# A change to a kernel

A Trainium2 kernel in Tile. Each change is traced through the code before it is run; then its result is given, and at the end why.

## The inputs

From the reference program:

~~~python
D_MODEL = 1024
BATCH = 1
SEQ = 1024
DEPTH = 2
N_MIXERS = 2
HEAD_DIM = 64
MIX_HEADS = 12
MEM_HEADS = 4
MIX_WIDTH = MIX_HEADS * HEAD_DIM
MEM_WIDTH = MEM_HEADS * HEAD_DIM
MEM_TOKENS = 256
MLA_Q_RANK = 384
MLA_KV_RANK = 256
MLA_NOPE_DIM = 64
MLA_ROPE_DIM = 32
MLA_V_DIM = 64
MLA_QK_DIM = MLA_NOPE_DIM + MLA_ROPE_DIM
ROPE_BASE = 10000.0
Q_BLOCK = 128
RWKV_DECAY_RANK = 64
RWKV_A_RANK = 64
RWKV_GATE_RANK = 160
RWKV_GN_EPS = 64e-5
D_FF = 4 * D_MODEL
LN_EPS = 1e-5
RMS_EPS = 1e-6
ALPHA = (2.0 * DEPTH) ** 0.25
BETA = (8.0 * DEPTH) ** -0.25
N_MLA_LAYERS = (DEPTH + 1) // 2
N_RWKV_LAYERS = DEPTH // 2
MLA_IN_COLS = MLA_Q_RANK + MLA_KV_RANK + MLA_ROPE_DIM + MEM_WIDTH
RWKV_TM_COLS = 3 * MIX_WIDTH + RWKV_DECAY_RANK + RWKV_A_RANK + RWKV_GATE_RANK
RWKV_IN_COLS = RWKV_TM_COLS + MEM_WIDTH
kernel_name = "mla_rwkv7_interleaved_deepnorm_memory"
~~~

The reference program's inputs, by name, type and shape:

~~~text
x: float32 [1, 1024, 1024]
mem: float32 [1, 256, 1024]
positions: int32 [1, 1024]
mem_ln_g: float32 [1024]
mem_ln_b: float32 [1024]
w_mem_kv: float32 [1024, 512]
mla_w_in: float32 [1, 1024, 928]
mla_q_norm: float32 [1, 384]
mla_w_q_up: float32 [1, 384, 1152]
mla_kv_norm: float32 [1, 256]
mla_w_kv_up: float32 [1, 256, 1536]
rwkv_w_in: float32 [1, 1024, 2848]
rwkv_mu: float32 [1, 2592]
rwkv_w0: float32 [1, 768]
rwkv_w2: float32 [1, 64, 768]
rwkv_a0: float32 [1, 768]
rwkv_a2: float32 [1, 64, 768]
rwkv_g2: float32 [1, 160, 768]
rwkv_k_k: float32 [1, 768]
rwkv_k_a: float32 [1, 768]
rwkv_r_k: float32 [1, 12, 64]
rwkv_gn_g: float32 [1, 768]
rwkv_gn_b: float32 [1, 768]
w_out: float32 [2, 1024, 1024]
ln1_g: float32 [2, 1024]
ln1_b: float32 [2, 1024]
w_ff1: float32 [2, 1024, 4096]
w_ff2: float32 [2, 4096, 1024]
ln2_g: float32 [2, 1024]
ln2_b: float32 [2, 1024]
~~~

## The kernel

This version passes the check below. Parts that the changes do not touch are left out, as marked.

~~~python
import math
from contextlib import ExitStack
import numpy as np
import concourse.bass as bass
import concourse.tile as tile
from concourse import mybir
from concourse._compat import with_exitstack
F32 = mybir.dt.float32
F32R = mybir.dt.float32r
BF16 = mybir.dt.bfloat16
I32 = mybir.dt.int32
AF = mybir.ActivationFunctionType
ALU = mybir.AluOpType
AX = mybir.AxisListType
PSUM = bass.MemoryType.PSUM
DRAM = bass.MemoryType.DRAM
P = 128
T = 1024
D = 1024
KT = D // P
H = 512
NPAIR = 6
# ... lines 23 to 29 stand in the diff
QK_SCALE = 96.0 ** -0.5
MEM_SCALE = 64.0 ** -0.5
TWO_PI = 2.0 * math.pi
_COLS = {}
_n = 0
for _name, _w in [("qn", 3), ("kvn", 2), ("mu", 21), ("w0", 6), ("a0", 6), ("kk", 6), ("ka", 6),
                  ("rk", 6), ("gng", 12), ("gnb", 12), ("invf", 1), ("memg", 8), ("memb", 8),
                  ("lng", 24), ("lnb", 24)]:
    _COLS[_name] = _n
    _n += _w
NCOL = _n
def f32(ap):
    return ap.bitcast(F32)
class Halves:
    def __init__(self, *t):
        self.t = t
    def __getitem__(self, i):
# ... lines 47 to 51 left out
class Trunk:
    def __init__(self, ctx, tc, a, out):
        self.ctx, self.tc, self.nc, self.a, self.out = ctx, tc, tc.nc, a, out
        nc = self.nc
        pool = lambda name, bufs=1, **k: ctx.enter_context(tc.tile_pool(name=name, bufs=bufs, reuse_waits="tile", **k))
# ... lines 57 to 65 left out
        self.dp = ctx.enter_context(tc.tile_pool(name="scratch", bufs=1, space=DRAM))
# ... lines 67 to 71 left out
        self.ident = self.cst[:, 0:P]
        self.ones = self.cst[:, P : 2 * P]
        self.new_x()
    def pad(self, pool, n):
        pool.tile([P, n // 4], F32, name="pad", bufs=1)
    def x_tile(self, part, j, dt=F32R):
        return self.xp.tile([P, 4, T], dt, name=f"X{part}{j}", tag=f"X{part}{j}")
# ... lines 79 to 83 left out
    def load_split(self, src, shape, pool=None):
        nc = self.nc
        raw = self.raw()
        n = int(np.prod(shape))
        rv = raw[:, :n]
        if len(shape) == 2:
            rv = rv.rearrange("p (a b) -> p a b", a=shape[0])
        nc.sync.dma_start(rv, src)
        hi, lo = self.split_pair(pool)
        self.split(hi[:, :n], lo[:, :n], raw[:, :n])
        if len(shape) == 2:
            r = lambda t: t[:, :n].rearrange("p (a b) -> p a b", a=shape[0])
            return r(hi), r(lo)
        return hi[:, :n], lo[:, :n]
# ... lines 98 to 102 left out
    def more_weights(self, stack, name):
        wx = stack.enter_context(self.tc.tile_pool(name=name, bufs=2, reuse_waits="tile"))
        wy = stack.enter_context(self.tc.tile_pool(name=name + "r", bufs=1, reuse_waits="tile"))
# ... lines 106 to 112 left out
    def split(self, hi, lo, src):
        h = self.nc.scalar.copy(hi, src)
# ... lines 115 to 141 left out
    def last_layernorm(self, r, g, b, dst, st):
        nc = self.nc
        y, t = self.row_scale(r, st)
        for i, (c, q) in enumerate(((slice(0, H), nc.sync), (slice(H, D), nc.scalar))):
# ... lines 146 to 148 left out
    def row_scale(self, r, st=None):
        nc, sm = self.nc, self.sm
        small = lambda name: sm.tile([P, 2], F32, name=f"ln2_{name}", bufs=2)[:, 0:1]
        mv = sm.tile([P, 2, 2], F32, name="ln2_mv", bufs=2)[:, 0, :]
        halves = range(2 if st is None else 1)
        st = sm.tile([P, 2, 2, 6], F32, name="ln2_st", bufs=2)[:, 0] if st is None else st
# ... lines 155 to 167 left out
    def normalise2(self, r):
        nc, sm = self.nc, self.sm
        small = lambda name: sm.tile([P, 2], F32, name=f"ln2_{name}", bufs=2)
        st = sm.tile([P, 2, 2, 6], F32, name="ln2_st", bufs=2)
        mv = sm.tile([P, 2, 2], F32, name="ln2_mv", bufs=2)
# ... lines 173 to 189 left out
    def columns(self, r, q, psp, x, n, pin=lambda i: i, between=None):
        nc = self.nc
        for jj in range(2):
            ps = psp.tile([P, 2, 2 * P], F32, name="ps_tr", tag="tr")
            for j in range(2):
                k = 4 * q + 2 * jj + j
                for i in range(2):
                    pin(nc.tensor.transpose(ps[:, j, i * P : (i + 1) * P], r[:, i, k * P : (k + 1) * P], self.ident))
# ... lines 198 to 202 left out
    def to_T(self, r, tt, psp, n, pin=lambda i: i, between=None):
        cs = slice(tt * P, (tt + 2) * P)
# ... lines 205 to 208 left out
    def load_rows(self, pool, i, tag):
        t = pool.tile([P, D], F32, name=tag, tag=tag)
        self.nc.sync.dma_start(t, self.a["rows"][i : i + 1, :].broadcast_to([P, D]))
        return t
    def memory(self, mp, psum, mk, mv):
# ... lines 214 to 222 left out
        for t in range(2):
            self.normalise(mt[:, t, :])
            for q in range(2):
                ps = psum(("pt", "o")[q])
                for j in range(4):
                    nc.tensor.transpose(ps[:, j * P : (j + 1) * P], mt[:, t, (4 * q + j) * P : (4 * q + j + 1) * P], self.ident)
# ... lines 229 to 231 left out
                ks, ts_ = slice(4 * q, 4 * q + 4), slice(t * P, (t + 1) * P)
# ... lines 233 to 236 left out
        for u in range(4):
            wh, wl = self.load_split(a["w_mem_kv"].rearrange("(k p) f -> p k f", p=P)[:, 2 * u : 2 * u + 2, :], (2, 512))
            for kk in range(2):
                k = 2 * u + kk
                for m in range(2):
                    ms = slice(m * P, (m + 1) * P)
                    self.mm3(pk[m][:, :NM], wh[:, kk, ms], wl[:, kk, ms], mh[:, k, :], ml[:, k, :], k == 0, k == KT - 1)
                    self.mm3(pv[m][:, :NM], mh[:, k, ms], ml[:, k, ms], wh[:, kk, NM:], wl[:, kk, NM:], k == 0, k == KT - 1)
        for m in range(2):
            nc.scalar.copy(mk[0:64, 2 * m, :], pk[m][0:64, :NM])
            nc.scalar.copy(mk[64:P, 2 * m + 1, :], pk[m][64:P, :NM])
# ... lines 248 to 289 left out
    def fetch_o(self, kt, to=None, cs=slice(0, T)):
        to = kt if to is None else to
        raw = self.raw()[:, cs]
        self.nc.sync.dma_start(raw, self.o_d[kt * P : (kt + 1) * P, cs])
        self.split(self.Xh[:, to, cs], self.Xl[:, to, cs], raw)
    def rope_table(self, tb, pool):
        nc, a = self.nc, self.a
        R, C, S = slice(64, P), slice(64, 96), slice(96, P)
# ... lines 298 to 308 left out
        c2 = round((TWO_PI - c1) * 2.0 ** 21) / 2.0 ** 21
        c3 = TWO_PI - c1 - c2
# ... lines 311 to 319 left out
    def mla(self):
        nc, a, sm = self.nc, self.a, self.sm
        self.o_d = self.dp.tile([D, T], F32, name="o_d0")
        with ExitStack() as so:
            pool = lambda st, name, bufs=1, **k: st.enter_context(self.tc.tile_pool(name=f"at_{name}", bufs=bufs, reuse_waits="tile", **k))
# ... lines 325 to 333 left out
            with ExitStack() as s:
                self.more_weights(s, "wx_at")
                ip = pool(s, "in")
                tp = pool(s, "t", 2)
# ... lines 338 to 348 left out
                cmp_ = ip.tile([P, P], F32, name="cmp")
# ... lines 350 to 353 left out
                def sumsq(ps, h, off):
                    sq = tp.tile([P, H], F32, name="sq", tag="sq")
# ... lines 356 to 455 left out
            with ExitStack() as s:
                kp = pool(s, "k")
# ... lines 458 to 573 left out
    def rwkv(self, rows_src):
        nc, a, sm = self.nc, self.a, self.sm
        res_src = rows_src
        NC = QT // CH
# ... lines 578 to 582 left out
        with ExitStack() as so:
            pool = lambda st, name, bufs=1, **k: st.enter_context(self.tc.tile_pool(name=f"rw_{name}", bufs=bufs, reuse_waits="tile", **k))
# ... lines 585 to 598 left out
            def in_proj(w, h):
                hs = slice(h * H, (h + 1) * H)
                psms.append(psms.pop(0))
# ... lines 602 to 605 left out
            def shifted(ps, m, h, out, pr=None):
                pm = shp.tile([P, H], F32, name="pm", bufs=1)
                if pr is None:
                    pr = shp.tile([P, H + 1], F32, name="pr", bufs=2)
                    nc.scalar.copy(pr[:, 1:], ps)
                if h == 0:
                    nc.gpsimd.memset(pr[:, 0:1], 0.0)
                    carry[m] = sm.tile([P, 1], F32, name="carry", tag="carry", bufs=8)
# ... lines 614 to 618 left out
            def weights(m, pool=None):
                return self.load_split(w_in[:, :, m * P : (m + 1) * P], (8, P), pool)
            def project():
# ... lines 622 to 629 left out
                for m in range(2):
                    w = weights(3 + m)
                    for h in range(2):
                        t = rp.tile([P, H], F32, name="rkv_st")
                        nc.scalar.copy(t, in_proj(w, h))
# ... lines 635 to 638 left out
            def first_out():
                R = self.R = Halves(self.x_tile("h", 1, F32), self.x_tile("l", 1, F32))
                self.Xh, self.Xl = Halves(self.x_tile("h", 0)), Halves(self.x_tile("l", 0))
                for ks in ((0, 1), (2, 3)):
                    for k in ks:
                        self.fetch_o(k)
                    wo = [self.load_split(a["w_out"][1, k * P : (k + 1) * P, :], (1024,)) for k in ks]
                    for tt in range(KT):
                        if ks[0] == 0:
                            nc.sync.dma_start(R[:, tt, :], res_src[tt * P : (tt + 1) * P, :])
                        for nh in range(2):
                            self.out_part(psm, R, tt, nh, ks, wo, ks[0] == 0)
                            yield 1
                self.fetch_o(6, 0)
                self.fetch_o(7, 1)
            def remember():
# ... lines 655 to 663 left out
                def soft(n):
# ... lines 665 to 671 left out
                    nc.scalar.copy(pe, ps)
                    mx = sm.tile([P, 2], F32, name="mmx")
                    l = sm.tile([P, 2], F32, name="ml")
                    nc.vector.tensor_reduce(mx, pe, axis=AX.X, op=ALU.max)
# ... lines 676 to 679 left out
                    nc.vector.tensor_mul(pe, pe, l[:, :, None].broadcast_to([P, 2, NM]))
                def weigh(n):
# ... lines 682 to 684 left out
                    for j in range(4):
                        nc.tensor.transpose(pT[:, j, :], pe[:, j // 2, (j % 2) * P : (j % 2 + 1) * P], self.ident)
                    nc.scalar.copy(pt.rearrange("p a b -> p (a b)"), pT.rearrange("p a b -> p (a b)"))
# ... lines 688 to 692 left out
                    nc.scalar.copy(st[:, i * P : (i + 1) * P], po)
# ... lines 694 to 703 left out
            def fill(n):
                for _ in range(n):
                    if next(pieces, 0) == 0:
                        break
            with ExitStack() as s:
                ip = pool(s, "lora")
                tp = pool(s, "lt", 3)
                psms.append(pool(s, "psm2", 2, space=PSUM))
                psms.append(psms[-1])
# ... lines 713 to 716 left out
                full = lambda name, bufs=1: tp.tile([P, H], F32, name=name, bufs=bufs)
# ... lines 718 to 723 left out
                for i in range(2):
                    nc.sync.dma_start(gb[i], a["rows"][2 + i : 3 + i, :].broadcast_to([P, D]))
                def affine(t):
                    x = af.tile([P, D], F32, name="affx", tag="affx", bufs=2)
# ... lines 728 to 732 left out
                def low_rank():
                    with ExitStack() as st:
                        for ins in self.anchors:
                            st.enter_context(self.tc.issue_after(ins))
                        for i in (0, 1, 3):
                            w = Ws[i]
                            for g in range(0, P, 64 if i < 3 else 32):
                                e = g + (64 if i < 3 else 32)
                                if (g // (e - g)) % 2 == 0:
                                    nc.scalar.copy(w[g:e, :], wl[g:e, i, :])
                                else:
                                    nc.scalar.copy(wt[g:e, :], wl[g:e, i, :])
                                    nc.vector.tensor_sub(w[g:e, :], wl[g:e, i, :], f32(wt[g:e, :]))
                        self.split(Ws[2], Ws[4], wl[:, 2, :])
                for h, m in ((h, m) for h in range(2) for m in range(3)):
                    if h and m == 0:
                        low_rank()
                    hs = slice(h * H, (h + 1) * H)
# ... lines 751 to 758 left out
                    if m == 0:
                        for c, R, fn in (("w", slice(0, 64), AF.Tanh), ("a", slice(64, P), AF.Copy)):
# ... lines 761 to 768 left out
                    else:
# ... lines 770 to 772 left out
                        xt = tp.tile([P, H], F32R, name="xt", bufs=1)
                        nc.scalar.copy(Xg[0:64, hs], x2[0:64, :])
                        nc.scalar.copy(xt[64:P, :], x2[64:P, :])
                        nc.vector.tensor_sub(Xg[64:P, hs], x2[64:P, :], f32(xt[64:P, :]))
                for p in range(NPAIR):
                    pc = slice(p * P, (p + 1) * P)
                    for h in range(2):
                        hs = slice(h * H, (h + 1) * H)
                        for j, bias in enumerate(("w0", "a0", None)):
                            ps = psl.tile([P, H], F32, name="ps_l", tag="l")
                            st = tp.tile([P, H], F32, name="l_st", tag="l_st")
# ... lines 784 to 797 left out
                fill(12)
                psms[:] = [psm]
            with ExitStack() as s:
                kp = pool(s, "k")
                lp = pool(s, "ld", 2)
                tp = pool(s, "t")
                up = pool(s, "u", 2)
                psg = pool(s, "psg", 2, space=PSUM)
                psi = pool(s, "psi", 2, space=PSUM)
                psq = pool(s, "psq", 1, space=PSUM)
                psx = pool(s, "psx", 1, space=PSUM)
                A, B = slice(0, 64), slice(64, P)
                HD = ((A, 0), (B, 1))
                cm = kp.tile([P, 8, P], F32, name="cm")
                nc.sync.dma_start(cm.rearrange("p a b -> p (a b)"), a["consts"][:, 1664:2688])
                MM, blk = (cm[:, i, :] for i in (0, 2))
                M1, M2 = cm[:, 1, 0:CH], cm[:, 1, CH:P]
                selk = cm[:, 4:8, :]
                hsel = kp.tile([P, 2], F32, name="hsel")
                nc.sync.dma_start(hsel, a["consts"][:, 2688:2690])
                rm = kp.tile([P, QT], F32, name="rm")
                nc.vector.memset(rm, 1.0)
                nc.vector.memset(rm.rearrange("p (c t) -> p c t", t=CH)[:, :, 0:1], 0.0)
                cmp_ = kp.tile([P, P], F32, name="cmpk")
# ... lines 822 to 836 stand in the diff
                def prepare(n):
                    d = DU[n] = {}
                    gr, q = n // 4, n % 4
# ... lines 840 to 853 stand in the diff
                        nc.sync.dma_start(t, rkv_d[pa + u].rearrange("(j i) t -> i j t", i=P)[:, :, gs])
                        ld.append(t)
                        t = lp.tile([P, 2, QT], F32, name="sga")
                        nc.sync.dma_start(t, lo_d[pa + u].rearrange("(j i) t -> i j t", i=P)[:, 0:2, gs])
                        sa.append(t)
                    pk = psx.tile([P, 8], F32, name="ps_ss", tag="x")
                    for u in range(2):
                        sq = t1("sq")
                        nc.scalar.activation(sq, ld[u][:, 1, :], AF.Square, scale=self.col("kk", pa + u))
                        for t in range(2):
                            c = 4 * u + 2 * t
                            nc.tensor.matmul(pk[:, c : c + 2], sq[:, t * P : (t + 1) * P], hsel, start=True, stop=True)
                    ss = sm.tile([P, 8], F32, name="ss")
                    nc.vector.tensor_scalar(ss, pk, 1e-24, None, op0=ALU.max)
                    rs = self.rsqrt(ss, 8, "kk")
                    nc.vector.tensor_copy(cmp_[:, 0:8], rs)
                    pT = psx.tile([P, P], F32, name="ps_kT", tag="x")
                    nc.tensor.transpose(pT, cmp_, self.ident)
                    cT = tp.tile([P, P], F32, name="kT")
                    nc.scalar.copy(cT, pT)
                    pb = psx.tile([P, 2, QT], F32, name="ps_kb", tag="x")
                    for u in range(2):
                        for t in range(2):
                            nc.tensor.matmul(pb[:, u, t * P : (t + 1) * P], selk[:, 2 * u + t, :], cT, start=True, stop=True)
                    d["kk"] = []
                    for u in range(2):
                        kk = t1("kk", 2)
# ... lines 881 to 891 stand in the diff
                            nc.tensor.transpose(pv[:, u, t, :], ld[u][:, 2, t * P : (t + 1) * P], self.ident)
                    ev = W.rearrange("p u (w two) h i -> p u w two h i", two=2)
# ... lines 894 to 904 stand in the diff
                    nc.gpsimd.memset(pt[:, :, 0:1], 1.0)
                    nc.scalar.activation(pt[:, :, 1:], c3(L), AF.Exp, scale=-DECAY_C)
                    pi = t1("pi")
                    nc.scalar.activation(pi, L, AF.Exp, scale=DECAY_C)
# ... lines 909 to 951 stand in the diff
                    for t in range(1, 15):
                        w = 15 - t
                        tmp = up.tile([64, 56], F32, name="xtmp", bufs=1)[:, : t * w].rearrange("p (s w) -> p s w", s=t)
                        nc.gpsimd.tensor_mul(tmp, nb[:, t : t + 1, t + 1 :].broadcast_to([64, t, w]), xb[:, 0:t, t : t + 1].broadcast_to([64, t, w]))
                        nc.gpsimd.tensor_add(xb[:, 0:t, t + 1 :], xb[:, 0:t, t + 1 :], tmp)
# ... lines 957 to 962 stand in the diff
                    f2 = lambda t: t.rearrange("p c t -> p (c t)")
                    for M in (M1, M2):
                        for u in range(2):
                            XT = up.tile([P, NC, CH], F32, name="XT", bufs=1)
                            nc.vector.transpose(f2(XT), f2(X[:, u]))
                            pq = psi.tile([P, NC, CH], F32, name="ps_q", tag="i")
                            for c in range(NC):
                                for R, hd in HD:
                                    nc.tensor.matmul(pq[R, c, :], N[R, u, c, :], XT[R, c, :], start=True, stop=True)
                            Q = up.tile([P, NC, CH], F32, name="Q")
                            nc.vector.tensor_mul(Q, pq, M[:, None, :].broadcast_to([P, NC, CH]))
                            px = psi.tile([P, NC, CH], F32, name="ps_x", tag="i")
                            for c in range(NC):
                                for R, hd in HD:
                                    nc.tensor.matmul(px[R, c, :], Q[R, c, :], X[R, u, c, :], start=True, stop=True)
# ... lines 978 to 984 stand in the diff
                    U2 = range(2)
                    yq = psq.tile([P, 2, NC, CH], F32, name="ps_y", tag="y")
                    first = []
                    def tail(c):
                        for u in U2:
                            for R, hd in HD:
                                mm(yq[R, u, c, :], Rm[R, u, c, :], W[R, u, c, hd, :], start=False, stop=True, skip_group_check=True)
                    anchors.clear()
                    for c in range(NC):
                        more = c < NC - 1 or nW is not None
                        qt = psq.tile([P, 2, 3, CH], F32, name="ps_q", tag="q")
                        with ExitStack() as order:
                            for i, (u, R, hd) in enumerate((u, R, hd) for u in U2 for R, hd in HD):
                                m = mm(qt[R, u, 0, :], ark[:, u, c, hd, 0:64], W[:, u, c, hd, :], start=i < 2, stop=True, skip_group_check=True)
                                if i == 0:
                                    anchors.append(m.ins)
                                if i < 2:
                                    order.enter_context(self.tc.issue_after(m.ins))
                            if more:
                                for u in U2:
                                    for R, hd in HD:
                                        mm(qt[R, u, 2, :], self.ident[:, 64 * hd : 64 * hd + 64], W[:, u, c, hd, :], start=False, stop=False, skip_group_check=True)
                        Rs = up.tile([P, 2, CH], F32, name="Rs", bufs=1)
                        nc.vector.tensor_copy(Rs, qt[:, :, 0, :])
                        with ExitStack() as order:
                            for ins in first:
                                order.enter_context(self.tc.issue_after(ins))
                            for u in U2:
                                for R, hd in HD:
                                    i = mm(yq[R, u, c, :], ark[:, u, c, hd, 64:P], W[:, u, c, hd, :], start=len(first) < 2, stop=False, skip_group_check=True)
                                    if len(first) < 2:
                                        first.append(i.ins)
                                        order.enter_context(self.tc.issue_after(i.ins))
                        for u in U2:
                            for R, hd in HD:
                                mm(qt[R, u, 1, :], X[R, u, c, :], Rs[R, u, :], start=False, stop=True, skip_group_check=True)
                        if c:
                            tail(c - 1)
                        for R, hd in HD:
                            nc.vector.tensor_copy(W[R, :, c, hd, :], qt[R, :, 1, :])
                        if more:
                            for u in U2:
                                for R, hd in HD:
                                    mm(qt[R, u, 2, :], bkt[:, u, c, 64 * hd : 64 * hd + 64], W[:, u, c, hd, :], start=False, stop=True, skip_group_check=True)
                            for R, hd in HD:
                                dst = W[R, :, c + 1, hd, :] if c < NC - 1 else nW[R, :, 0, hd, :]
                                nc.vector.tensor_mul(dst, qt[R, :, 2, :], pC[R, :, c : c + 1].broadcast_to([64, 2, CH]))
                    tail(NC - 1)
                    nc.scalar.copy(yd.rearrange("p u c i -> p (u c i)"), yq.rearrange("p u c i -> p (u c i)"))
                def finish(n):
                    d = DU.pop(n)
                    pa, gs = d["pa"], d["gs"]
                    y8 = d["yd"].rearrange("p u c i -> p (u c) i")
                    gt = tp.tile([P, 2, QT], F32, name="gt")
# ... lines 1039 to 1041 left out
                    nc.vector.tensor_reduce(mn, y8, axis=AX.X, op=ALU.add)
                    nc.vector.tensor_scalar(mn, mn, 1.0 / CH, None, op0=ALU.mult)
                    nc.vector.tensor_sub(y8, y8, mn[:, :, None].broadcast_to([P, 8, CH]))
                    ysq = tp.tile([P, 8, CH], F32, name="ysq", tag="o")
                    nc.scalar.activation(ysq, y8, AF.Square)
                    nc.vector.tensor_reduce(vr, ysq, axis=AX.X, op=ALU.add)
                    nc.vector.tensor_scalar(vr, vr, 1.0 / CH, 64e-5, op0=ALU.mult, op1=ALU.add)
                    rs2 = self.rsqrt(vr, 8, "gn")
                    nc.vector.tensor_mul(y8, y8, rs2[:, :, None].broadcast_to([P, 8, CH]))
                    o = tp.tile([P, 2, QT], F32, name="o", tag="o")
                    po = psx.tile([P, 2, NC, CH], F32, name="ps_yo", tag="x")
                    for u in range(2):
                        for c in range(NC):
                            for R, hd in HD:
                                nc.tensor.matmul(po[R, u, c, :], d["yd"][R, u, c, :], self.ident[R, R], start=True, stop=True)
                    for u in range(2):
                        j = pa + u
                        nc.scalar.activation(c3(o[:, u, :]), po[:, u], AF.Identity, scale=self.col("gng", j), bias=self.col("gnb", j))
                    nc.vector.tensor_add(o, o, d["bv"])
                    nc.vector.tensor_mul(o, o, gt)
# ... lines 1062 to 1089 stand in the diff
        ps = psm.tile([P, H], F32, name="ps_o", tag="mm")
        for k, (wh, wl) in zip(ks, wo):
            self.mm3(ps, self.Xh[:, k, ts_], self.Xl[:, k, ts_], wh[:, ns], wl[:, ns], k == ks[0], k == ks[-1])
        if first:
            nc.vector.scalar_tensor_tensor(R[:, tt, ns], R[:, tt, ns], ALPHA, ps, op0=ALU.mult, op1=ALU.add)
        else:
            nc.vector.tensor_add(R[:, tt, ns], R[:, tt, ns], ps)
    def out_row(self, pso, R, tt, ks, wo, first):
        nc = self.nc
        ts_ = slice(tt * P, (tt + 1) * P)
        ps = pso.tile([P, D], F32, name="ps_o", tag="o2")
        for nh in range(2):
            ns = slice(nh * H, (nh + 1) * H)
            for k, (wh, wl) in zip(ks, wo):
                self.mm3(ps[:, ns], self.Xh[:, k, ts_], self.Xl[:, k, ts_], wh[:, ns], wl[:, ns], k == ks[0], k == ks[-1])
        if first:
            nc.vector.scalar_tensor_tensor(R[:, tt, :], R[:, tt, :], ALPHA, ps, op0=ALU.mult, op1=ALU.add)
        else:
            nc.vector.tensor_add(R[:, tt, :], R[:, tt, :], ps)
    def out_and_ff(self, layer, res_src, res_dst, last, R=None):
# ... lines 1110 to 1114 left out
        pool_of = lambda st: lambda name, bufs=1, **k: st.enter_context(self.tc.tile_pool(name=f"{name}{layer}", bufs=bufs, reuse_waits="tile", **k))
        wv = a["w_ff1"][layer].rearrange("(k p) f -> p k f", p=P)
        quad = lambda t: t.rearrange("p (a b) -> p a b", b=P)
        T0, T1 = slice(0, H), slice(H, T)
        with ExitStack() as s:
# ... lines 1120 to 1127 left out
            with ExitStack() as s1:
                pool = pool_of(s1)
                np_ = pool("nw")
                tp = pool("tb")
                new = lambda i, dt=F32R: np_.tile([P, 4, T], dt, name=f"N{i}", tag=f"N{i}")
                TB = [tp.tile([P, 4, 1024], F32R, name=f"TB{i}") for i in range(2)]
                blk = lambda t: t.rearrange("p a (b c) -> p (a b) c", c=H)
                T2, T3 = ([blk(TB[i][:, 2 * j : 2 * j + 2, :]) for i in range(2)] for j in range(2))
# ... lines 1136 to 1140 left out
                def products(ps, A, B, fresh):
                    for k in range(4):
                        for i, (x, y) in enumerate(((0, 0), (0, 1), (1, 0))):
                            yield nc.tensor.matmul(ps, A[x][:, k, :], B[y][:, k, :], start=fresh and k == 0 and i == 0,
                                                   stop=k == 3 and i == 2, skip_group_check=True)
                def ahead(p):
                    if not SR:
                        SR.append(region(0))
                    cq.append(slot(F32))
# ... lines 1150 to 1153 left out
                    we.append({"A11": [quad(t[:, 0:H]) for t in z], "A12": [quad(t[:, H:]) for t in z]})
                rawp = pool("traw1")
                eb = []
                def blocks(p, pool=None):
                    raw, w = [], {}
                    for j in range(2):
# ... lines 1160 to 1162 left out
                        raw.append(t)
# ... lines 1164 to 1168 left out
                    if p >= EARLY:
                        wb = [t.rearrange("p (k f) -> p k f", k=4) for t in self.split_pair()]
                        w["A12"], w["A22"] = ([t[:, :, c] for t in wb] for c in (slice(0, P), slice(P, 2 * P)))
                        self.split(wb[0], wb[1], raw[1])
                    else:
                        if p % 2 == 0:
                            eb.append(self.split_pair())
# ... lines 1176 to 1189 left out
                with ExitStack() as s2:
# ... lines 1191 to 1197 left out
                    span = lambda tt: (slice(tt * P, (tt + 2) * P), slice(tt % 4 * P, (tt % 4 + 2) * P), tt // 2 % 2)
                    rows_of = lambda tt: R.t[tt // 4][:, tt % 4 : tt % 4 + 2, :]
                    def norm(tt):
                        chain.append(self.normalise2(rows_of(tt)))
                        nc.sync.dma_start(n_d[tt * P : (tt + 2) * P, :].rearrange("(t p) d -> p t d", p=P), rows_of(tt))
                    def first_half(tt):
                        cs, es, i = span(tt)
                        norm(tt)
                        for q, K in enumerate((K0, K1)):
                            self.columns(rows_of(tt), q, pst, B0[q][i], 2 * layer)
                            split(K, cs, B0[q][i])
                    def second_half(tt, between):
                        cs, es, i = span(tt)
                        x0, x1, t = (xq.tile([P, 4, 2 * P], F32, name=n, tag=n, bufs=b) for n, b in (("x0", 2), ("x1", 1), ("xt", 1)))
                        for q, x in enumerate((x0, x1)):
                            self.columns(rows_of(tt), q, pst, x, 2 * layer, pin, between)
# ... lines 1214 to 1227 left out
                    if R is None:
# ... lines 1229 to 1233 left out
                        wo = []
                        for k in range(8):
                            to = (TB[k // 2][:, 2 * (k % 2), :], TB[k // 2][:, 2 * (k % 2) + 1, :]) if k < 4 else slot_pair() if k < 6 else self.split_pair()
                            wo.append(self.load_into(a["w_out"][layer, k * P : (k + 1) * P, :], *to))
                        for h in (0, 4):
                            for tt in range(h, h + 4):
                                self.out_row(pso, R, tt, range(4), wo, True)
                            for tt in range(h, h + 4):
                                self.out_row(pso, R, tt, range(4, 8), wo[4:], False)
# ... lines 1243 to 1247 left out
                    else:
                        K1 = new(0), new(1)
                        region = lambda i: self.x_tile("hl"[i], 1)
                        part, wo = [(6, 0), (7, 1), (4, 2), (5, 3)], self.wo
                        for k, _ in part[2:]:
                            wo.append(self.load_into(a["w_out"][layer, k * P : (k + 1) * P, :], *slot_pair()))
                        self.fetch_o(4, 2, slice(QT * 3, T))
                        self.fetch_o(5, 3, slice(QT * 3, T))
                        for tt in range(KT):
                            self.out_row(pso, R, tt, range(4), wo, False)
# ... lines 1258 to 1267 left out
                    def early():
                        for p in range(EARLY):
                            if p >= 2:
                                ahead(p)
                            c = cq[p][:, 0:H]
                            A, B = bank(psB, "ps_f"), bank(psA, "ps_f2")
                            yield from products(A, we[p]["A11"], B11, True)
                            nc.scalar.copy(c, A)
                            yield from products(B, we[p]["A12"], B21, True)
                            nc.vector.tensor_add(c, c, B)
                            As.append(A)
                            todo.append(p)
                    stream = early()
                    def fill(*counts):
                        def between(g):
                            for _, m in zip(range(counts[g]), stream):
                                pin(m)
                        return between
                    second_half(4, fill(0, 6, 6, 16))
                    rest = second_half(6, fill(0, 6, 6, 99))
                    SR.append(region(1))
# ... lines 1289 to 1295 left out
                T4 = [blk(t4p.tile([P, 2, 1024], F32R, name=f"T4{i}")) for i in range(2)]
                self.pad(t4p, 224)
                for i in range(2):
                    split(T4, slice(2 * i * P, 2 * (i + 1) * P), B0[1][i])
                cring = [cp[:, i, :] for i in range(2)] + [B0[1][i].rearrange("p a b -> p (a b)")[:, j * H : (j + 1) * H] for i in range(2) for j in range(2)]
                def product(ps, A, B, fresh):
                    for _ in products(ps, A, B, fresh):
                        pass
                def buffer():
                    cring.append(cring.pop(0))
# ... lines 1306 to 1313 left out
                def first(p, w):
                    A, B = bank(psB, "ps_f"), bank(psB, "ps_f2")
                    product(A, w["A11"], B11, True)
                    cq.append(slot(F32))
# ... lines 1318 to 1357 left out
                for p in range(NFF // 2):
                    w = blocks(p) if p else w0
                    A = As[p] if p < EARLY else first(p, w)
# ... lines 1361 to 1369 left out
    def second_product(self, layer, res_dst, last, n_d, h_rows, s, pool_of, pst, slot, cp):
# ... lines 1371 to 1373 left out
        N = NFF // 2
# ... lines 1375 to 1378 left out
        two = lambda t, n=2: t[:, : n * H].rearrange("p (n t) -> p n t", n=n)
        full = [[two(t[:, i + j, :]) for j in range(2)] for t in parts for i in (0, 2)]
        R = pool("res").tile([P, KT, D], F32, name="R")
# ... lines 1382 to 1384 left out
        D_ = lambda p, n: (ka if p < N // 2 else kb)[:, p % (N // 2) : p % (N // 2) + n, :]
        psx = pool("psx", 2, space=PSUM)
        X = [p.tile([P, H], F32, name="ps_y", tag=t) for p, t in ((psx, "x"), (psx, "x"), (pst, "tr"), (pst, "tr"))]
# ... lines 1388 to 1437 left out
        def fill(stream, n=6):
            def between(g):
                for _, m in zip(range(n), stream):
                    pin(m)
            return between
# ... lines 1443 to 1480 left out
        for p in steps:
# ... lines 1482 to 1485 left out
            A, B = operand(hidden(S2_, p), next(home)), operand(t22, next(home))
# ... lines 1487 to 1534 left out
        for i, p in enumerate(steps):
# ... lines 1536 to 1541 left out
            A, B = operand(hidden(A22_, p), z[0]), operand(D_(p, 2), z[1])
# ... lines 1543 to 1581 left out
def pack(inputs):
# ... lines 1583 to 1594 left out
    rkv = lambda m: [m[..., j * 768 + p * P : j * 768 + (p + 1) * P] for p in range(NPAIR) for j in range(3)]
# ... lines 1596 to 1629 left out
        for hd in range(2):
# ... lines 1631 to 1635 left out
    t1, t2 = w[:, 640:656], w[:, 656:672]
# ... lines 1637 to 1658 left out
def kernel(**inputs):
# ... lines 1660 to 1664 left out
    for name, v in packed.items():
        v = np.ascontiguousarray(v)
        arrays[f"in_{name}_dram"] = v
        args.append(nc.dram_tensor(f"in_{name}_dram", v.shape, mybir.dt.from_np(v.dtype), kind="ExternalInput").ap())
    args.append(nc.dram_tensor("out_0_dram", (T, D), F32, kind="ExternalOutput").ap())
# ... lines 1670 to 1673 left out
~~~

## The check

Each version is built for the chip and then run in the instruction-level simulator with its race detector on. The run must end, and the outputs must be finite and agree with the reference within bounds. A version can fail by a data race, a semaphore race, a deadlock, NaN or inf, wrong values, a read of memory that it has not written, or a refusal by the build. The simulator fills memory that was never written with NaN and refuses most reads of bytes that still belong to an earlier tile. Tile gives a tile its slot at its first write; tiles of one tag take their slots in the order in which the code first writes them, while other ready work may be reordered; a deadlock over slots is found when the kernel is built. The race detector takes semaphore waits and drains, with what follows from them, as order. Queue order serves between TensorE's matmuls and transposes, except in the row-tile case below; on another engine it does not order a compute instruction's write after an earlier compute instruction's read, whatever the distance. It also counts as data races, when nothing orders them, two engines on one PSUM bank and 32-partition quadrant, reads included; two matmuls from different row tiles of one tiling mode into one bank and quadrant; and two Pool instructions in which different Q7 cores both read or both write the same 16 partitions, the cores being counted from each operand's start partition. A wait on an engine's compute instruction covers its earlier compute instructions. Most reads of SBUF or PSUM bytes last written under another tensor's name are refused, padding included.

## Change 1, to the kernel above

~~~diff
--- before.py
+++ after.py
@@ -23,7 +23,7 @@
 NFF = 4096 // P
 NM = 256
 CH = 64
-FILL = (4, 4, 3, 4, 5, 3, 11, 9, 8, 9, 9, 0, 7)
+FILL = (4, 3, 4, 3, 4, 3, 11, 9, 7, 7, 7, 7, 7)
 QT = 256
 ALPHA = 4.0 ** 0.25
 DECAY_C = math.exp(-0.5)
@@ -822,15 +822,14 @@
                 self.pad(kp, 96)
                 self.pad(tp, 96)
                 ARK = [kp.tile([P, 2, NC, 2, P], F32, name=f"ARK{i}") for i in range(2)]
-                BKz = kp.tile([P, NC, 2, P], F32, name="BKz")
-                for t in [cmp_, BKz]:
-                    nc.gpsimd.memset(t, 0.0)
+                nc.gpsimd.memset(cmp_, 0.0)
+                nc.gpsimd.memset(ARK[0], 0.0)
                 PITCH = 16 * QT * 2 + 16
                 ND, XD = ([self.dp.tile([8, PITCH], F32, name=f"{c}{i}") for i in range(2)] for c in ("nd", "xd"))
                 rows_of = lambda t, hd: t.rearrange("a b -> (a b)")[4 * PITCH * hd : 4 * PITCH * hd + 64 * 512].rearrange("(s f) -> s f", f=512)
                 blocks_of = lambda t, h: t[h, 0 : 16 * 512].rearrange("(s u t) -> u s t", s=16, u=8)[:, :, 0:16]
                 for t in XD:
-                    nc.sync.dma_start(t.rearrange("a b -> (a b)").rearrange("(p f) -> p f", p=P), BKz.rearrange("p c h t -> p (c h t)")[:, 0 : PITCH // 16])
+                    nc.sync.dma_start(t.rearrange("a b -> (a b)").rearrange("(p f) -> p f", p=P), ARK[0].rearrange("p u c h t -> p (u c h t)")[:, 0 : PITCH // 16])
                 c3 = lambda t: t.rearrange("p (c t) -> p c t", t=CH)
                 t1 = lambda name, bufs=1, tag=None: tp.tile([P, QT], F32, name=name, tag=tag or name, bufs=bufs)
                 DU = {}
@@ -840,14 +839,9 @@
                     d["gs"] = gs = slice(q * QT, (q + 1) * QT)
                     d["pa"] = pa = 2 * gr
                     d["ark"] = ARK[n % 2]
-                    d["N"], d["R"] = (up.tile([P, 2, NC, CH], F32, name=c) for c in "NR")
+                    d["NR"] = up.tile([P, 2, NC, 2 * CH], F32, name="NR", bufs=3)
                     d["pC"] = up.tile([P, 2, NC], F32, name="pC", bufs=3)
-                    d["bv"] = up.tile([P, 2, QT], F32, name="bv")
-                    d["bkt"] = up.tile([P, 2, NC, P], F32, name="bkt")
-                    d["W"] = W = up.tile([P, 2, NC, 2, CH], F32, name="W")
-                    if q == 0:
-                        nc.gpsimd.memset(W[A, :, 0, 0, :], 0.0)
-                        nc.gpsimd.memset(W[B, :, 0, 1, :], 0.0)
+                    d["AR"], d["BK"], d["rkk"] = [], [], []
                     ld, sa = [], []
                     for u in range(2):
                         t = lp.tile([P, 3, QT], F32, name="rkv")
@@ -881,11 +875,39 @@
                         nc.vector.scalar_tensor_tensor(kk, ld[u][:, 1, :], self.col("kk", pa + u), pb[:, u, :], op0=ALU.mult, op1=ALU.mult)
                         d["kk"].append(kk)
                     d["ld"], d["sa"] = ld, sa
-                def products(n):
+                def early(n):
                     d = DU[n]
-                    ld, W = d["ld"], d["W"]
                     for u in range(2):
-                        unit(d, u, ld[u], d["sa"][u], d["kk"][u])
+                        decays(d, u, d["ld"][u], d["sa"][u], d["kk"][u])
+                    substitute(n)
+                def late(n):
+                    d = DU[n]
+                    ld = d["ld"]
+                    d["bv"] = up.tile([P, 2, QT], F32, name="bv")
+                    d["bkt"] = up.tile([P, 2, NC, P], F32, name="bkt")
+                    d["W"] = W = up.tile([P, 2, NC, 2, CH], F32, name="W")
+                    if n % 4 == 0:
+                        nc.gpsimd.memset(W[A, :, 0, 0, :], 0.0)
+                        nc.gpsimd.memset(W[B, :, 0, 1, :], 0.0)
+                    for u in range(2):
+                        ark, AR, BK = d["ark"][:, u], d["AR"][u], d["BK"][u]
+                        ga = psg.tile([P, NC, P], F32, name="ps_ga", tag="g")
+                        for c in range(NC):
+                            for R, hd in HD:
+                                nc.tensor.matmul(ga[HD[1 - hd][0], c, :], BK[R, c, 1, :], AR[R, c, :, :].rearrange("p h t -> p (h t)"), start=True, stop=True)
+                        for R, hd in HD:
+                            O = HD[1 - hd][0]
+                            nc.scalar.copy(ark[R, :, hd, :], AR[R].rearrange("p c h t -> p c (h t)"))
+                            nc.vector.tensor_mul(ark[O, :, hd, :], ga[O], MM[O, None, :].broadcast_to([64, NC, P]))
+                        pbk = psg.tile([P, NC, P], F32, name="ps_bk", tag="g")
+                        for c in range(NC):
+                            nc.tensor.transpose(pbk[:, c, :], BK[:, c, :, :].rearrange("p h t -> p (h t)"), self.ident)
+                        nc.scalar.copy(d["bkt"][:, u, :, 0:64], pbk[:, :, 0:64])
+                        for R, hd in HD:
+                            nc.scalar.copy(d["bkt"][R, u, :, 64:P], pbk[HD[1 - hd][0], :, 64:P])
+                        pbv = psx.tile([P, QT], F32, name="ps_bv", tag="x")
+                        nc.tensor.matmul(pbv, blk, d["rkk"][u], start=True, stop=True)
+                        nc.vector.tensor_mul(d["bv"][:, u, :], pbv, ld[u][:, 2, :])
                     pv = psg.tile([P, 2, 2, P], F32, name="ps_vt", tag="g")
                     for u in range(2):
                         for t in range(2):
@@ -894,11 +916,10 @@
                     for e, R in ((0, A), (1, B)):
                         nc.scalar.copy(ev[B, :, :, e, 0, :], pv[R, :, :, 0:64])
                         nc.scalar.copy(ev[A, :, :, e, 1, :], pv[R, :, :, 64:P])
-                def unit(d, u, rkv, sga, kk):
+                def decays(d, u, rkv, sga, kk):
                     p = d["pa"] + u
-                    r, k, v = (rkv[:, j, :] for j in range(3))
+                    r, k = rkv[:, 0, :], rkv[:, 1, :]
                     sg, at = sga[:, 0, :], sga[:, 1, :]
-                    ark, Rm, Nm, bkz = d["ark"][:, u], d["R"][:, u], d["N"][:, u], BKz
                     L = t1("L")
                     nc.vector.tensor_tensor_scan(L, rm, sg, 0.0, op0=ALU.mult, op1=ALU.add)
                     pt = tp.tile([P, NC, CH + 1], F32, name="pt")
@@ -909,43 +930,31 @@
                     nc.scalar.copy(d["pC"][:, u, :], pt[:, :, CH])
                     tk = t1("tk")
                     nc.scalar.activation(tk, at, AF.Identity, scale=self.col("ka", p), bias=oka[:, p : p + 1])
-                    AR = tp.tile([P, NC, 2, CH], F32, name="AR")
+                    AR = tp.tile([P, NC, 2, CH], F32, name="AR", bufs=2)
                     F = tp.tile([P, NC, 2, CH], F32, name="F")
+                    BK = tp.tile([P, NC, 2, CH], F32, name="BK", bufs=2)
                     nc.vector.scalar_tensor_tensor(AR[:, :, 0, :], c3(kk), -1.0, pt[:, :, 0:CH], op0=ALU.mult, op1=ALU.mult)
                     nc.vector.tensor_mul(F[:, :, 0, :], c3(kk), c3(at))
                     nc.vector.tensor_mul(F[:, :, 1, :], c3(k), c3(tk))
                     nc.vector.tensor_mul(AR[:, :, 1, :], c3(r), pt[:, :, 1:])
-                    bz = lambda hd: bkz[:, :, hd, :].rearrange("p c (h t) -> p c h t", h=2)
-                    nc.vector.tensor_mul(bz(0)[A], F[A], c3(pi)[A][:, :, None, :].broadcast_to([64, NC, 2, CH]))
-                    for j in range(2):
-                        nc.vector.tensor_mul(bz(1)[B, :, j, :], F[B, :, 1 - j, :], c3(pi)[B])
-                    for R, hd in HD:
-                        ga = psg.tile([P, NC, P], F32, name="ps_ga", tag="g")
-                        for c in range(NC):
-                            nc.tensor.matmul(ga[:, c, :], bkz[:, c, hd, :], AR[:, c, :, :].rearrange("p h t -> p (h t)"), start=True, stop=True)
-                        nc.vector.tensor_mul(ark[:, :, hd, :], ga, MM[:, None, :].broadcast_to([P, NC, P]))
-                        nc.scalar.copy(Nm[R], ark[R, :, hd, 0:64])
-                        nc.scalar.copy(Rm[R], ark[R, :, hd, 64:P])
-                        nc.scalar.copy(ark[R, :, hd, :], AR[R].rearrange("p c h t -> p c (h t)"))
-                    for c2 in range(0, NC, 2):
-                        pbk = psg.tile([P, 2, 4, CH], F32, name="ps_bk", tag="g")
-                        for c in range(2):
-                            for hd in range(2):
-                                nc.tensor.transpose(pbk[:, c, 2 * hd : 2 * hd + 2, :], bkz[:, c2 + c, hd, :], self.ident)
-                        nc.scalar.copy(d["bkt"][:, u, c2 : c2 + 2, :].rearrange("p c (h j) -> p c h j", h=2), pbk[:, :, 0:4:3, :])
-                    rkk = t1("rkk", tag="sq")
+                    nc.vector.tensor_mul(BK, F, c3(pi)[:, :, None, :].broadcast_to([P, NC, 2, CH]))
+                    ga = psg.tile([P, NC, P], F32, name="ps_gn", tag="g")
+                    for c in range(NC):
+                        for R, hd in HD:
+                            nc.tensor.matmul(ga[R, c, :], BK[R, c, 0, :], AR[R, c, :, :].rearrange("p h t -> p (h t)"), start=True, stop=True)
+                    nc.vector.tensor_mul(d["NR"][:, u], ga, MM[:, None, :].broadcast_to([P, NC, P]))
+                    rkk = t1("rkk", 2)
                     nc.vector.scalar_tensor_tensor(c3(rkk), c3(r), self.col("rk", p), F[:, :, 1, :], op0=ALU.mult, op1=ALU.mult)
-                    pbv = psx.tile([P, QT], F32, name="ps_bv", tag="x")
-                    nc.tensor.matmul(pbv, blk, rkk, start=True, stop=True)
-                    nc.vector.tensor_mul(d["bv"][:, u, :], pbv, v)
-                def invert(n):
-                    d = DU[n]
-                    N = d["N"]
+                    d["AR"].append(AR)
+                    d["BK"].append(BK)
+                    d["rkk"].append(rkk)
+                def substitute(n):
                     nd, xd = ND[n % 2], XD[n % 2]
+                    N = DU[n]["NR"].rearrange("p u c t -> p (u c) t")[:, :, 0:CH]
                     nb = up.tile([64, 16, 16], F32, name="nb", bufs=1)
                     xb = up.tile([64, 16, 16], F32, name="xb", bufs=1)
                     for R, hd in HD:
-                        nc.sync.dma_start(rows_of(nd, hd), N[R].rearrange("p u c t -> p (u c t)"))
+                        nc.sync.dma_start(rows_of(nd, hd).rearrange("s (a t) -> s a t", t=CH), N[R])
                     for h in range(8):
                         nc.sync.dma_start(nb[8 * h : 8 * h + 8], blocks_of(nd, h))
                     nc.gpsimd.tensor_copy(xb, nb)
@@ -957,6 +966,10 @@
                     nc.gpsimd.memset(xb.rearrange("p s t -> p (s t)")[:, 0:256:17], 1.0)
                     for h in range(8):
                         nc.sync.dma_start(blocks_of(xd, h), xb[8 * h : 8 * h + 8])
+                def merge(n):
+                    d = DU[n]
+                    xd = XD[n % 2]
+                    N = d["NR"][:, :, :, 0:CH]
                     d["X"] = X = up.tile([P, 2, NC, CH], F32, name="X")
                     for R, hd in HD:
                         nc.sync.dma_start(X[R].rearrange("p u c t -> p (u c t)"), rows_of(xd, hd))
@@ -978,7 +991,8 @@
                             nc.vector.tensor_add(X[:, u], X[:, u], px)
                 def sequence(n):
                     d = DU[n]
-                    ark, Rm, bkt, W, X, pC = (d[k] for k in ("ark", "R", "bkt", "W", "X", "pC"))
+                    ark, bkt, W, X, pC = (d[k] for k in ("ark", "bkt", "W", "X", "pC"))
+                    Rm = d["NR"][:, :, :, CH:]
                     d["yd"] = yd = up.tile([P, 2, NC, CH], F32, name="yd", bufs=1)
                     nW = DU[n + 1]["W"] if n % 4 < 3 else None
                     mm = nc.tensor.matmul
@@ -1062,28 +1076,30 @@
                     nc.sync.dma_start(self.o_d[pa * P : (pa + 2) * P, gs].rearrange("(u i) t -> i u t", i=P), o)
                 N = 2 * NPAIR
                 prepare(0)
-                products(0)
-                invert(0)
+                early(0)
+                late(0)
+                merge(0)
                 fill(FILL[12])
                 prepare(1)
-                products(1)
+                early(1)
+                late(1)
                 for n in range(N):
                     sequence(n)
                     if n + 1 < N:
-                        invert(n + 1)
+                        merge(n + 1)
                     if n + 2 < N:
                         prepare(n + 2)
+                        early(n + 2)
                     finish(n)
                     if n + 2 < N:
-                        products(n + 2)
+                        late(n + 2)
                     for c, m in enumerate(anchors):
                         with self.tc.issue_after(m):
                             fill((FILL[n] + c) // NC)
-                    if n == N - 2:
-                        fill(99)
-                        self.wo = [self.load_split(a["w_out"][1, k * P : (k + 1) * P, :], (1024,)) for k in (6, 7)]
-                        for kt in (4, 5):
-                            self.fetch_o(kt, kt - 2, slice(0, QT * 3))
+                fill(99)
+                self.wo = [self.load_split(a["w_out"][1, k * P : (k + 1) * P, :], (1024,)) for k in (6, 7)]
+                for kt in (4, 5):
+                    self.fetch_o(kt, kt - 2, slice(0, QT * 3))
     def out_part(self, psm, R, tt, nh, ks, wo, first):
         nc = self.nc
         ts_, ns = slice(tt * P, (tt + 1) * P), slice(nh * H, (nh + 1) * H)
~~~

### Trace

1. Hunks in order.
- `FILL` counts change; only the pace of the `pieces` moves.
- `BKz` is removed; `ARK[0]` is zeroed and becomes the source that zeroes `XD`.
- `prepare`: `N`, `R` merge into `NR` ([P,2,4,128], bufs=3); `bv`, `bkt`, `W` move out.
- `products` splits into `early` and `late`. `late` makes `bv`, `bkt`, `W`, a `ps_ga` (tag g) written crosswise by both heads, one `ps_bk` per u, `ps_bv` (tag x).
- `unit` becomes `decays`: `AR`, `BK` bufs=2, `rkk` gets its own tag with bufs=2, `ps_gn` (tag g) holds both heads.
- `invert` splits into `substitute` and `merge`; `Rm` is a slice of `NR`.
- Loop order: sequence(n), merge(n+1), prepare/early(n+2), finish(n), late(n+2); the `n == N - 2` block moves after the loop.

2. Zeroing `XD`. `PITCH = 16*256*2+16 = 8208`; 8×8208/128 = 513 = `PITCH // 16`. `ARK[0]` has 2·4·2·128 = 2048 columns, all written by the memset under its own name. late(0) overwrites it after the DMA's read, a dependency on one tile that Tile tracks. Closed.

3. SBUF slots. `NR`(n+2) is first written in early(n+2), after sequence(n); live are NR(n+1), NR(n+2): three slots suffice. `AR`, `BK`, `rkk` are written twice per early and read in late of the same n, before early(n+3): two slots fit exactly. finish(n) lies between and uses tags `gt`, `o`, `x` only. `rkk` left tag `sq`, so prepare does not compete for it. `W`, `bkt`, `bv` (bufs 2): late(n+2) follows finish(n), which frees n. `rkv` (bufs 2): late(n+2) reads ld before prepare(n+3). sequence(n) needs `DU[n+1]["W"]`, made in late(n+1) of the previous trip or the prologue. `xb`, `nb` are single and used within substitute. No cycle appears.

4. DRAM staging. substitute(n+2) writes `ND[n%2]`, `XD[n%2]`; merge(n) read `XD[n%2]` a trip earlier; merge(n+1) reads the other parity. The source `N[R]` is [64, 8, 64] with step 128, destination "s (a t) -> s a t" with f=512: shapes agree, and the layout equals the old (u c t).

5. Space per partition. Added: NR 3×4 KiB = 12 against N+R 2×2×2 KiB = 8 (+4); AR +2; BK +4; rkk +2. Removed: BKz 4·2·128·4 B = 4 KiB. Net +8 KiB. The other pools are in omitted lines, so no total can be formed. PSUM: `ps_ga`, `ps_gn`, `ps_bk` are each [P,4,128] fp32 = 2 KiB, one bank, as tag g was before.

6. `ps_gn` in decays. c=0: hd 0 runs `matmul(ga[A,0,:], BK[A,0,0,:], AR[A,0])`, K=64 rows from partition 0, output partitions 0–63; hd 1 uses rows 64–127, output 64–127. These are different row tiles into one bank, but quadrants 0–1 against 2–3. For every c up to 3 row tile A only writes quadrants 0–1. No shared quadrant inside the tile; merge's `pq[R, c, :]` has that shape too. The old block was lhsT [b | k] for head 0 and [k | b] for head 1, so rows R of each head held b·[a|r]; `BK[R,c,0,:]` is b·pi, and `MM` rows R mask it as before. N and Rm agree.

7. `ps_ga` in late. Head 0: rows A, output `ga[B]`; head 1: rows B, output `ga[A]`. Within the tile each quadrant has one row tile again. The old head 0 had k·[a|r] on rows B, masked by MM[B]; the new `ark[O,:,hd,:] = ga[O]*MM[O]` matches, and `ark[R]` takes AR[R]. `ga[O]` is read from PSUM with one SBUF input, legal; only VectorE reads it. ScalarE and VectorE write disjoint SBUF parts of `ark`.

8. Does a bank see both row tiles on one quadrant across tiles? `ps_gn` gives quadrants 0–1 to row tile A; `ps_ga` gives them to row tile B. Both share tag g with two slots. Allocation per trip: gn(u0), gn(u1), ga(u0), bk(u0), ga(u1), bk(u1), vt: seven, so `ps_ga`(u0) takes a slot last used by a `ps_gn`. The Trainium skill, "PSUM — Partial Sum Buffer", states that different row tiles may not use one bank at once and that such writes into one bank and quadrant collide. The slot passes only at release, which depends on all accessors. The last accessor of `ps_gn` is `nc.vector.tensor_mul(d["NR"][:, u], ga, ...)`, which reads all 128 partitions and waits on every matmul into it; the first `ps_ga` matmul must wait on that VectorE read as a cross-engine overwrite. The chain matmul → semaphore → VectorE → semaphore → matmul orders the two row tiles. Backwards, `ps_gn` follows `ps_bk` or `ps_vt`, full-row transposes read out by ScalarE. Closed by that read.

9. `bkt`. Old transposes of bkz[c,hd] (free [b|k] or [k|b], nonzero on the head's rows): slot 0 gave head 0 columns 0:64 with partitions A = b, B = k; slot 3 gave head 1 columns 64:128 with A = k, B = b. New: transposing BK[:,c] puts b on partitions A, k on B, columns 0:64 head 0, 64:128 head 1. `bkt[:,u,:,0:64] = pbk[:,:,0:64]` gives b/k for head 0. `bkt[A,..,64:P] = pbk[B]` = k and `bkt[B] = pbk[A]` = b: equal to the old layout. A ScalarE copy between halves of PSUM and SBUF is the form of `ev[B,...] <- pv[R,...]`; starts are 0 and 64. All three readers are ScalarE, so no second engine reads the bank. Four `start` transposes in one bank overwrite and never accumulate. Every byte of `bkt` is written.

10. `BK = F * pi` has two SBUF inputs both starting at partition 0, and writes all 128 partitions, and the `ps_gn` and `ps_ga` matmuls take only the head's own rows (`BK[R, ...]`), so nothing needs the zero fill that BKz had. `W` zeroing under `n % 4 == 0` equals the old `q == 0`; the two Pool memsets touch halves A and B as before. `W[R,:,0,hd]` for other n comes from sequence(n−1), after late(n).

11. Tail. After the loop `fill(99)` drains `first_out`, which ends with `fetch_o(6,0)`, `fetch_o(7,1)`. `fetch_o(4,2,…)`, `fetch_o(5,3,…)` read `o_d` rows 512–767, columns 0:768, written by finish(8..10), and overwrite Xh[2], Xh[3] after their out_part reads. `first_out` yields 32; new FILL[12]+FILL[0..2] = 7+4+3+4 = 18 before finish(3) completes pairs 0–1, the same 7+4+4+3 = 18 as before. Through n=6 the new sum is 39 against 41, so `o_d` fetches come no earlier. The other generators in `pieces` are omitted and are not judged. The `wo` split pairs are now taken later, with `pieces` exhausted.

12. Weighing. No printed line yields a race, a stale read or a layout error. The riskiest new access is the crosswise `ps_ga` matmul reusing a bank that `ps_gn` wrote with the opposite row tile, closed by the VectorE read into `d["NR"][:, u]`. The open point is 8 KiB more SBUF against an unformed total. The forecast is a pass.

Verdict before the run: it passes the check (chance of passing: 66 in 100).

### Result

The version passed the check. It also gave the right result on a Trainium2 chip.

## Why change 1 passed

A near version failed with a data race:

~~~text
PsumBankConflict: PSUM bank conflict (core 0): PE WRITE(ps_bk_11071) and the earlier PE WRITE(ps_bk_11071) both use PSUM bank 2, partitions 64-95, and nothing orders them: the earlier instruction is PE instruction #6389 and engine PE is only synchronized with PE instructions through #6376. PSUM collision: two Tensor Engine matmuls from different row tiles (stationary operands at SBUF partitions 64 and 0, tiling mode 64x64) write the same PSUM bank quadrant (partitions 64-127 and 64-127) without ordering. The PE array runs different row tiles of one tiling mode concurrently; on trn2 this is NRT error 1004 (PSUM_COLLISION) at 4 or more fp32 columns per matmul and silently wrong sums at 1-2 col [cut]
~~~

From that version to this one:

~~~diff
--- before.py
+++ after.py
@@ -902,8 +902,8 @@
                         pbk = psg.tile([P, NC, P], F32, name="ps_bk", tag="g")
                         for c in range(NC):
-                            for j in range(2):
-                                for R, hd in HD:
-                                    nc.tensor.matmul(pbk[HD[(j + hd) % 2][0], c, R], BK[R, c, j, :], self.ident[R, R], start=True, stop=True)
-                        nc.scalar.copy(d["bkt"][:, u], pbk)
+                            nc.tensor.transpose(pbk[:, c, :], BK[:, c, :, :].rearrange("p h t -> p (h t)"), self.ident)
+                        nc.scalar.copy(d["bkt"][:, u, :, 0:64], pbk[:, :, 0:64])
+                        for R, hd in HD:
+                            nc.scalar.copy(d["bkt"][R, u, :, 64:P], pbk[HD[1 - hd][0], :, 64:P])
                         pbv = psx.tile([P, QT], F32, name="ps_bv", tag="x")
                         nc.tensor.matmul(pbv, blk, d["rkk"][u], start=True, stop=True)
~~~

The weakest place was the new `ps_bk` in `late`, one PSUM tile holding both heads. The rule is in the check, in the message and in the Trainium skill, "PSUM — Partial Sum Buffer": matmuls from different row tiles of one tiling mode must not write one bank and quadrant unordered, and TensorE queue order does not serve.

The near version wrote `pbk[HD[(j + hd) % 2][0], c, R]` from `BK[R, c, j, :]`. Partitions 64-127 of `pbk` got head 1 at j=0 (stationary operand at partition 64) and head 0 at j=1 (at partition 0), in different columns of one bank. The message matches: two writes to `ps_bk_11071`, bank 2, operands at partitions 64 and 0, tiling mode 64x64, outputs 64-127. It does not give c or j; the pair is likely those two.

This version keeps it right with `nc.tensor.transpose(pbk[:, c, :], BK[:, c, :, :]...)`, which takes all 128 partitions, so no row tiles are mixed. The swap of halves for head 1 moves to ScalarE: `nc.scalar.copy(d["bkt"][R, u, :, 64:P], pbk[HD[1 - hd][0], :, 64:P])`. `ps_gn` and `ps_ga` do use 64-row tiles, but each output half has one row tile per tile, and a VectorE read stands before a slot's reuse. The near version on a chip: not run.

The trace in hindsight. Steps 6 to 9 decided it. False steps: step 3, finish "uses tags `gt`, `o`, `x` only": `self.rsqrt(vr, 8, "gn")`, `mn`, `vr` also take tiles from unprinted lines. Step 8, "so `ps_ga`(u0) takes a slot last used by a `ps_gn`", is stated as certain; two slots make it likely, the free pool decides; "`ps_gn` follows `ps_bk` or `ps_vt`" omits gn(u1) possibly following gn(u0), and a `ps_gn` possibly following `ps_ga`(u1), which the VectorE read of `ps_ga` would close. Step 11, "come no earlier": its sums are right, since the four calls `fill((FILL[n] + c) // NC)` ask for `FILL[n]` pieces in all, but `fill` stops at a piece that yields 0 and `pieces` is not printed, so the sums alone do not show when a fetch comes; the 18 also leaves out the printed `fill(12)`, which is the same in both versions. The result settles the 8 KiB of SBUF (recounted 4+2+4+2−4) and the `o_d` timing.

To carry over. When two heads on partition halves share one PSUM tile, list for each bank and output quadrant which start partitions the stationary operands have; two different row tiles of one tiling mode on one bank and quadrant, with nothing ordering them, conflict even in disjoint columns. Transposing all 128 partitions at once and moving the swap of halves into the copy out of PSUM avoids it.
